# A change to a kernel

A Trainium2 kernel in raw Bass. Each change is traced through the code before it is run; then its result is given, and at the end why.

## The inputs

From the reference program:

~~~python
D_MODEL = 1024
BATCH = 1
SEQ = 256
DEPTH = 1
CHUNK = 64
Q_BLOCK = 128
EPS = 1e-6
FOX_HEADS = 4
FOX_DIM = 128
GDN_HEADS = 4
GDN_DK = 128
GDN_DV = 128
GDN_CONV = 4
SB_HEADS = 4
SB_DIM = 128
MEM_TOKENS = 256
MEM_HEADS = 4
MEM_DIM = 128
D_FF = 2816
FFN_CONV = 3
N_BRANCH = 3
FOX_W = FOX_HEADS * FOX_DIM
GDN_KW = GDN_HEADS * GDN_DK
GDN_VW = GDN_HEADS * GDN_DV
SB_W = SB_HEADS * SB_DIM
MEM_W = MEM_HEADS * MEM_DIM
IN_SPLITS = (
    FOX_W, FOX_W, FOX_W, FOX_HEADS,
    GDN_KW, GDN_KW, GDN_VW, GDN_HEADS, GDN_HEADS, GDN_VW,
    SB_W, SB_W, SB_W,
    N_BRANCH * D_MODEL,
)
N_IN = sum(IN_SPLITS)
RET_WIDTH = D_MODEL // 2
RET_HEADS = 4
RET_HEAD_DIM = RET_WIDTH // RET_HEADS
CONV_WIDTH = D_MODEL - RET_WIDTH
CONV_GROUPS = 8
CONV_K = 3
MIX_WIDTH = RET_WIDTH + CONV_WIDTH
IN_COLS = 4 * RET_WIDTH + 3 * CONV_WIDTH
CHUNK_2 = 128
ROPE_BASE = 10000.0
N_GROUPS = 8
EXPERTS_PER_GROUP = 8
N_EXPERTS = N_GROUPS * EXPERTS_PER_GROUP
TOP_K = 2
MOE_BLOCK = 128
def setup_inputs(seed=0):
    out = dict(first_inputs(seed))
    for name, value in second_inputs(seed + 1).items():
        if name != "x":
            out[name + "_2"] = value
    return out
def setup_inputs(seed=0):
    import zlib
    import numpy as np
    out = dict(_drawn_inputs(seed))
    spreads = {}
    factors = {'fox_qnorm': 5.192,
     'fox_knorm': 7.632,
     'gdn_onorm': 3.56,
     'gate_bias': 8.0,
     'norm_xq': 8.0,
     'norm_mem': 8.0,
     'mq_norm': 8.0,
     'mk_norm': 8.0,
     'ffn_conv_b': 4.565,
     'ret_gn_w_2': 5.577,
     'norm2_w_2': 3.207,
     'router_g_b_2': 8.0,
     'router_e_b_2': 8.0,
     'final_norm_w_2': 2.845}
    for name, (base, spread) in spreads.items():
        noise = np.random.default_rng([zlib.crc32(name.encode()), seed]).standard_normal(out[name].shape)
        drawn = base * np.exp(spread * noise) if base else spread * noise
        out[name] = __import__('jax').numpy.asarray(drawn.astype(out[name].dtype))
    for name, factor in factors.items():
        out[name] = (out[name] * factor).astype(out[name].dtype)
    return out
~~~

## The kernel

This version passes the check below. Parts that the changes do not touch are left out, as marked.

~~~python
from contextlib import ExitStack
import numpy as np
import concourse.bass as bass
from concourse import mybir
ALU = mybir.AluOpType
ACT = mybir.ActivationFunctionType
F32 = mybir.dt.float32
I32 = mybir.dt.int32
BF16 = mybir.dt.bfloat16
F32R = mybir.dt.float32r
AX = mybir.AxisListType.X
P = 128
T = 256
TT = T // P
D = 1024
DC = D // P
H = 4
CHUNK = 64
LEVELS = (1, 2, 4, 8, 16, 32)
FC = 2816 // P
E = 64
CAP = 32
GROUP = 4
NG = E // GROUP
MAXPASS = T // CAP
EPS = 1e-6
SCALE = P ** -0.5
NEG = -1e30
ROWS_W = 64 + H
SLOT = 4096
UNIT = 2048
RAW = 5
HIGH = 3
def columns(*parts):
    at, n = {}, 0
    for name, width in parts:
        at[name] = slice(n, n + width)
        n += width
    return at, n
C1, NC1 = columns(("ident", P), ("ones", 256), ("inv1024", P), ("eps", 1), ("before", P), ("slots", CAP),
                  ("first", E), ("steps", MAXPASS - 1),
                  ("inv128", P), ("tri", P), ("fox_mask", 384), ("sb_neg", 384), ("sb_mask", 384), ("chunk_mask", P),
                  ("levels", P * len(LEVELS)), ("sel", H * 256), ("negsel", H * P), ("reset", T))
C1_EARLY = C1["inv128"].start
C2, NC2 = columns(("rot", P), ("cosq", T), ("sinq", T), ("cosk", T), ("sink", T), ("decay", H * 384))
SM, NSM = columns(("norm_mix", DC), ("norm_xq", DC), ("norm_mem", DC), ("norm_ffn", DC), ("norm1", DC),
# ... lines 47 to 53 stand in the diff
UNITS += ["U0", "U1"]
for _j in range(FC // 2):
    UNITS += [f"U{_c}" for _c in (2 * _j + 2, 2 * _j + 3) if _c < FC] + [f"D{_j}"]
UNITS += [f"{_w}{_u}" for _w in ("q2", "k2", "v2", "gc2", "u2", "gb2", "g2", "o20", "o21") for _u in range(2)]
ORDER = {name: n for n, name in enumerate(UNITS)}
def program(nc, c1_in, c2_in, sm_in, rb_in, x_in, mem_in, dense_in, rows_w_in, router_w_in, final_w_in, experts_in, out):
    with ExitStack() as ctx:
        sems = {}
        def sem(name):
            if name not in sems:
                sems[name] = ctx.enter_context(nc.semaphore(name))
            return sems[name]
        WORDS = 57128
        arena_at = -(-nc.sbuf_base // 32) * 32
        arena = ctx.enter_context(nc.sbuf_tensor("arena", [P, WORDS], F32))
        psum = ctx.enter_context(nc.psum_tensor("psum", [P, 8, 512], F32))
        warm_out = ctx.enter_context(nc.sbuf_tensor("warm_out", [P, 16], F32))
        n_iter_i = ctx.enter_context(nc.sbuf_tensor("n_iter_i", [P, 1], I32))
        def half(v, w=T):
            return v.rearrange("p (a b) -> p a b", b=w)
        def placed(name, at, shape, dtype=F32):
            assert at + int(np.prod(shape)) <= WORDS, (name, at, shape)
            t = nc.alloc_sbuf_tensor_at(name, [P, *shape], dtype, offset=arena_at + 4 * at)
            return t[(slice(None),) * (1 + len(shape))]
        def rounded(name, at, *shape):
            return placed(name, at, shape, F32R)
        def carve(stage, at, *parts):
            tensors = {}
            for name, *shape in parts:
                tensors[name] = placed(f"{stage}_{name}", at, shape)
                at += int(np.prod(shape))
            return tensors, at
        A, FREE = carve("a", 0, ("gdn_qk", H, 2, T), ("gdn_v", H, T), ("kd", 2 * H, 2, P), ("k_in", 2 * H, P),
# ... lines 87 to 90 left out
        w_high = rounded("w_high", RING + RAW * UNIT, HIGH, UNIT)
        RINGS_END = RING + (RAW + HIGH) * UNIT
# ... lines 93 to 95 left out
        c1, sm, rb, x, h, sq = (B[k] for k in ("c1", "sm", "rb", "x", "h", "sq"))
        H_AT = LATE - 3 * DC * T
        h_high, h_low = rounded("h_high", H_AT, DC, T), rounded("h_low", H_AT + DC * T, DC, T)
        AB, _ = carve("a", LATE, ("t", 2 * H, P), ("u", 2 * H, P), ("fox_q", H, T), ("fox_k", H, T), ("fox_v", TT, 512),
                      ("sb_q", H, T), ("sb_k", H, T), ("sb_v", TT, 512), ("gz", H, T), ("v_in", 2 * H, P),
# ... lines 101 to 111 left out
        M_G = LATE + 4 * W4
        m_gained = rounded("m_gained_high", M_G, DC, T), rounded("m_gained_low", M_G + DC * T, DC, T)
# ... lines 114 to 151 left out
        class Banks:
# ... lines 153 to 166 left out
            def wait(self, eng, unit):
                n = self.units[unit]
                eng.wait_ge(*self.full(unit))
                return psum[:, self.banks[n % len(self.banks)], :]
            def release(self, eng, unit):
                eng.sem_inc(sem(f"{self.name}_empty{self.units[unit] % len(self.banks)}"), 1)
            def emptied(self, ins, unit):
                ins.then_inc(sem(f"{self.name}_empty{self.units[unit] % len(self.banks)}"), 1)
        proj = Banks("proj", (0, 1, 2, 3))
# ... lines 176 to 191 left out
        LAST = len(UNITS) - 1
        def place(name):
            return (ORDER[name] - LAST - 1) % RAW
        def loaded(name):
            n = place(name)
            return sem(f"unit_loaded{n}"), 16 * (1 + len([u for u in UNITS[:ORDER[name]] if place(u) == n]))
        def high(name):
            return w_high[:, ORDER[name] % HIGH, :]
        def low(name):
            return w_low[:, place(name), :]
        NORMS = ("mix", "mem", "xq", "ffn", "n1", "n2", "final")
# ... lines 203 to 206 left out
        GAINED = ("mix", "ffn", "n1")
# ... lines 208 to 214 left out
        def _(pe):
# ... lines 216 to 234 left out
            def unit(name, src=HI, ready=None, order=range(DC), by_chunk=False):
                w, seen = parts(name, DC), [0]
                ps = half(proj.fill(pe, name))
                for k, i in [(k, i) for k in order for i in range(2)] if by_chunk else [(k, i) for i in range(2) for k in order]:
                    chunk_ready(ready, k, seen)
                    last = product(ps[:, i, :], chunk_of(w, k, slice(i * P, (i + 1) * P)), chunk_of(src, k, slice(None)),
                                   k == order[0] and not (by_chunk and i), k == order[-1], skip_group_check=by_chunk)
                proj.filled(last, name)
                done[name] = proj.full(name)
# ... lines 244 to 256 left out
                for i in range(2):
                    n = 2 * (u % 2) + i
                    for k in range(H):
                        chunk_ready((ready, lambda k: k + 1) if u == 0 else None, k, seen)
                        last = product(ps[:, i, :], chunk_of(w, k, slice(n * P, (n + 1) * P)), chunk_of(src, k, slice(None)),
                                       k == 0, k == H - 1)
                proj.filled(last, f"{tile}{u}")
                done[name] = proj.full(f"{tile}{u}")
            def mean_square(name, first=0, last=DC):
                ps = aux.fill(pe, f"ms_{name}") if first == 0 else psum[:, 4 + aux.units[f"ms_{name}"] % 4, :]
                for k in range(first, last):
                    pe.wait_ge(sem("squares"), quarter(name, k // 2))
                    ins = mm(ps[:, 0:T], C("inv1024"), sq[:, k, :], start=(k == 0), stop=(k == DC - 1))
                if last == DC:
                    aux.filled(ins, f"ms_{name}")
            def head_sums(name, ready, src, width, weights="inv128", heads=range(H), counted=0):
                for hd in heads:
                    ps = aux.fill(pe, f"{name}{hd}")
                    pe.wait_ge(sem(ready), counted + hd + 1)
                    aux.filled(mm(ps[:, 0:width], C(weights, n=P), src(hd), start=True, stop=True), f"{name}{hd}")
            pe.wait_ge(sem("warm_ready"), 2)
            for _ in range(84):
                mm(psum[:, 7, 0:P], warm_zero, warm_zero, start=True, stop=True)
            ps = half(proj.fill(pe, "gq0"))
            w = [v.rearrange("p (k n) -> p k n", k=DC) for v in (high("gq0"), low("gq0"))]
            for k in range(DC):
                if k % 4 == 0:
                    pe.wait_ge(sem("w_low"), k // 4 + 1)
                pe.wait_ge(sem("gained_low"), gained("mix", k))
                for i in range(2):
                    last = product(ps[:, i, :], chunk_of(w, k, slice(i * P, (i + 1) * P)), chunk_of(m_gained, k, slice(None)),
                                   k == 0 and i == 0, k == DC - 1, skip_group_check=True)
            proj.filled(last, "gq0")
# ... lines 290 to 304 stand in the diff
            pe.wait_ge(sem("late_consts_loaded"), 16)
            pe.wait_ge(sem("gdn_rows"), 1)
            for unit_name, rows_of in (("tok", ((0, 64), (1, 64))), ("tok_beta", ((2, 32),))):
                ps = aux.fill(pe, unit_name)
                for t in range(TT):
                    for j, (row, base) in enumerate(rows_of):
                        o = (len(rows_of) * t + j) * H
                        last = mm(ps[:, o:o + H], A["rows"][base:base + H, row, t * P:(t + 1) * P],
                                  ident[base:base + H, base:base + H], start=True, stop=True)
                aux.filled(last, unit_name)
            for q in range(2):
                ps = half(aux.fill(pe, f"decay{q}"))
                for i in range(2):
                    hd = 2 * q + i
                    last = mm(ps[:, i, :], C("sel", H, hd * 256, P, 64), A["rows"][64:64 + H, 0, :], start=True, stop=True)
# ... lines 320 to 326 stand in the diff
                                       ("v", lambda hd: A["gdn_v"][:, hd, t * P:(t + 1) * P], "gdn_v")):
                    pe.wait_ge(sem(ready), H)
                    ps = aux.fill(pe, f"turn_{nm}{t}")
                    for hd in range(H):
                        last = nc.tensor.transpose(ps[:, hd * P:(hd + 1) * P], src(hd), ident)
                    aux.filled(last, f"turn_{nm}{t}")
            unit("sq1")
            for t in range(TT):
                for q in range(2):
                    ps = half(aux.fill(pe, f"kk{t}{q}"))
                    for i in range(2):
                        hd = 2 * q + i
                        tk = A["gdn_qk"][:, hd, :, t * P:(t + 1) * P]
                        last = mm(ps[:, i, :], tk[:, 1, :], tk, start=True, stop=True)
                    aux.filled(last, f"kk{t}{q}")
            def fox_scores(hd):
                ps = aux.fill(pe, f"fs{hd}")
                if hd == 0:
                    pe.wait_ge(sem("fox_c"), 1)
                pe.wait_ge(sem("fox_normed"), H + hd + 1)
                cs = A["rows"][0:H, 3, :]
                for t, (lo, n) in enumerate(((0, P), (P, T))):
                    o = ps[:, lo:lo + n]
                    mm(o, A["fox_q"][:, hd, t * P:(t + 1) * P], A["fox_k"][:, hd, 0:n], start=True, stop=False)
                    mm(o, C("negsel", H, hd * P, P), cs[:, 0:n], start=False, stop=False)
                    last = mm(o, cs[:, t * P:(t + 1) * P], C("sel", H, hd * 256, n), start=False, stop=True)
                aux.filled(last, f"fs{hd}")
            def fox_turn(hd):
                ps = aux.fill(pe, f"fpt{hd}")
                pe.wait_ge(sem("fox_p"), hd + 1)
                for j in range(3):
                    last = nc.tensor.transpose(ps[:, j * P:(j + 1) * P],
                                               A["s"][:, hd % 2, (0, 128, 256)[j]:(0, 128, 256)[j] + P], ident)
# ... lines 360 to 367 left out
            def sb_scores(hd):
                ps = aux.fill(pe, f"sz{hd}")
                if hd == 0:
                    pe.wait_ge(sem("sb_qkv"), 6)
                q, k = A["sb_q"][:, hd, :], A["sb_k"][:, hd, :]
# ... lines 373 to 461 left out
            for lv in range(len(LEVELS)):
# ... lines 463 to 466 left out
                elif lv < 3:
                    unit_tok(f"sv{lv - 1}")
# ... lines 469 to 732 left out
        def _(act):
            chain = [0]
            ac = nc.scalar.activation
            def link(ins):
                chain[0] += 1
                ins.then_inc(sem("act_chain"), 1)
                act.wait_ge(sem("act_chain"), chain[0])
# ... lines 740 to 744 left out
            def root(unit, out, n=T):
# ... lines 746 to 749 left out
                act.sem_inc(sem("root_ready"), 1)
# ... lines 751 to 762 left out
                    ac(dst[:, k, :], src[:, k, :], ACT.Copy, scale=S_(gain, k)).then_inc(sem("gained_high"), 1)
            w_next = [0]
            def ahead(name, n=HIGH):
                while w_next[0] <= min(ORDER[name] + n, LAST):
                    w = UNITS[w_next[0]]
                    act.wait_ge(*loaded(w))
                    if w_next[0] >= HIGH:
                        act.wait_ge(*done[UNITS[w_next[0] - HIGH]])
                    ac(high(w), raw[:, place(w), :], ACT.Copy).then_inc(sem("w_high"), 1)
                    w_next[0] += 1
            act.dma_start(sm, sm_in).then_inc(sem("small_loaded"), 16)
            act.wait_ge(sem("warm_ready"), 2)
            ac(warm_out[0:1, 0:1], warm_out[0:1, 15:16], ACT.Sqrt)
            warmed[0] += 1
            act.wait_ge(sem("small_loaded"), 16)
            def first_high(hf):
                c = slice(hf * UNIT // 2, (hf + 1) * UNIT // 2)
                act.wait_ge(sem("first_half_loaded") if hf == 0 else loaded(UNITS[0])[0], 16)
                ac(high(UNITS[0])[:, c], raw[:, place(UNITS[0]), c], ACT.Copy).then_inc(sem("w_high"), 1)
            for hf in range(2):
                act.wait_ge(sem(f"x_loaded{hf}"), 16)
                for k in range(hf * DC // 2, (hf + 1) * DC // 2):
                    ac(m_gained[0][:, k, :], x[:, k, :], ACT.Copy, scale=S_("norm_mix", k)).then_inc(sem("gained_high"), 1)
                first_high(hf)
            w_next[0] = 1
            squares("mix", x, lambda q: (sem(f"x_loaded{q // 2}"), 16))
            ahead(UNITS[0], 2)
            act.wait_ge(sem("consts_loaded"), 16)
            root("ms_mix", sq[:, 0, :])
            high_parts("mix", A["h"], h_high)
            cv = lambda ch, tap: S_("gdn_conv", 4 * ch + tap)
            def conv_dst(ch):
                return A["gdn_qk"][:, ch % H, ch // H, :] if ch < 2 * H else A["gdn_v"][:, ch % H, :]
            for nm, first in (("gq", 0), ("gk", H), ("gv", 2 * H)):
                for u in range(2):
                    if nm == "gq":
                        act.wait_ge(sem("up_scaled"), u + 1)
                        ps = A["fox_q"][:, 2 * u:2 * u + 2, :]
                    else:
                        ps = half(proj.wait(act, f"{nm}{u}"))
                    for i in range(2):
# ... lines 804 to 809 stand in the diff
            ac(rw[0:H, 4, :], ps[0:H, 0:T], ACT.Abs, bias=S_("rows", 0, 0, H))
            ac(rw[64:64 + H, 4, :], ps[64:64 + H, 0:T], ACT.Abs, bias=S_("rows", 2, 64, H))
            link(ac(rw[32:32 + H, 2, :], ps[32:32 + H, 0:T], ACT.Sigmoid))
            ac(rw[0:H, 4, :], rw[0:H, 4, :], ACT.Exp, scale=-1.0)
            ac(A["st"][64:64 + H, 30:31], S_("rows", 1, 64, H), ACT.Exp)
            link(ac(rw[64:64 + H, 4, :], rw[64:64 + H, 4, :], ACT.Exp, scale=-1.0))
            ac(rw[0:H, 5, :], rw[0:H, 4, :], ACT.Ln, bias=1.0)
            ac(rw[64:64 + H, 5, :], rw[64:64 + H, 4, :], ACT.Ln, bias=1.0).then_inc(sem("rows_ln"), 1)
            for ch in range(3 * H):
                act.wait_ge(sem("gdn_conv"), ch + 1)
# ... lines 820 to 835 stand in the diff
            ahead("fq1")
            act.wait_ge(sem("gdn_tail"), 1)
            ac(rw[64:64 + H, 1, :], rw[64:64 + H, 1, :], ACT.Exp).then_inc(sem("gdn_rows"), 1)
            for u in range(2):
                ps = proj.wait(act, f"fq{u}")
                proj.emptied(ac(A["fox_q"][:, 2 * u:2 * u + 2, :], half(ps), ACT.Copy), f"fq{u}")
                ahead(f"fq{u}")
            ahead("fk0")
            act.wait_ge(sem("gdn_cols"), 1)
            ac(A["tok"][:, :, 12:16], A["tok"][:, :, 0:4], ACT.Exp).then_inc(sem("gdn_egc"), 1)
            for q in range(2):
                ps = aux.wait(act, f"decay{q}")
                ac(A["eg"][:, 2 * q:2 * q + 2, :], half(ps), ACT.Exp).then_inc(sem("gdn_eg"), 1)
            ahead("fk1")
            for un in range(2 * H):
                act.wait_ge(sem("gdn_expo"), un + 1)
                ac(A["t"][:, un, :], A["t"][:, un, :], ACT.Exp).then_inc(sem("gdn_dt"), 1)
            for u in range(2):
                ps = proj.wait(act, f"fk{u}")
                link(ac(A["fox_k"][:, 2 * u:2 * u + 2, :], half(ps), ACT.Copy))
                proj.release(act, f"fk{u}")
                ahead(f"fk{u}")
            act.wait_ge(sem("gdn_k"), H)
            for hd in range(H):
                ac(sq[:, hd, :], A["fox_q"][:, hd, :], ACT.Square).then_inc(sem("fox_sq"), 1)
            for hd in range(H):
                ac(sq[:, H + hd, :], A["fox_k"][:, hd, :], ACT.Square).then_inc(sem("fox_sq"), 1)
            for j, nm in enumerate("qk"):
                ahead(f"fv{j}")
                for hd in range(H):
                    root(f"fss_{nm}{hd}", sq[:, j * H + hd, :])
            for u in range(2):
                ps = half(proj.wait(act, f"fv{u}"))
                proj.emptied(ac(A["fox_v"][:, :, u * 256:(u + 1) * 256], ps, ACT.Copy), f"fv{u}")
                ahead(f"fv{u}")
            def sb_evac(u):
                nm = ("sq", "sk", "sv")[u // 2]
                ps = half(proj.wait(act, f"{nm}{u % 2}"))
                if nm == "sv":
                    link(ac(A["sb_v"][:, :, (u % 2) * 256:(u % 2 + 1) * 256], ps, ACT.Copy))
                else:
                    c = slice(2 * (u % 2), 2 * (u % 2) + 2)
                    link(ac(A["sb_q" if nm == "sq" else "sb_k"][:, c, :], ps, ACT.Copy, scale=SCALE if nm == "sq" else 1.0))
# ... lines 879 to 885 stand in the diff
                for hd in range(H):
                    un = t * H + hd
                    ac(A["k_in"][:, un, :], ps[:, hd * P:(hd + 1) * P], ACT.Copy, scale=A["tok"][:, t, 16 + hd:17 + hd])
                    last = ac(A["k_tail"][:, un, :], ps[:, hd * P:(hd + 1) * P], ACT.Copy,
                              scale=A["tok"][:, t, 4 + hd:5 + hd])
                aux.emptied(last, f"turn_k{t}")
                ps = aux.wait(act, f"turn_v{t}")
                for hd in range(H):
                    un = t * H + hd
                    last = ac(A["v_in"][:, un, :], ps[:, hd * P:(hd + 1) * P], ACT.Copy,
                              scale=A["tok"][:, t, 8 + hd:9 + hd])
                aux.emptied(last, f"turn_v{t}")
            sb_evac(1)
            sb_evac(2)
            def solve_evac(lv, t):
                ps = aux.wait(act, f"x{lv}{t}")
                if lv == 0:
                    act.wait_ge(sem("fox_normed"), 2 * H)
                for hd in range(H):
                    un = t * H + hd
                    last = ac(A["xx"][:, un, :], ps[:, hd * P:(hd + 1) * P], ACT.Copy,
                              scale=A["tok"][:, t, 8 + hd:9 + hd])
                link(last)
                aux.release(act, f"x{lv}{t}")
                act.sem_inc(sem("gdn_xx"), 1)
            def softmax_exp(buf, st, pre, hd, spans):
                act.wait_ge(sem(f"{pre}_max"), hd + 1)
                for t, (lo, n) in enumerate(spans):
                    last = ac(buf[:, hd % 2, lo:lo + n], buf[:, hd % 2, lo:lo + n], ACT.Exp,
                              bias=st[:, 8 * (hd % 2) + 2 + t:8 * (hd % 2) + 3 + t],
                              accum_out=st[:, 8 * (hd % 2) + 4 + t:8 * (hd % 2) + 5 + t])
                last.then_inc(sem(f"{pre}_exp"), 1)
            FSP = ((0, P), (P, T))
            def turned(name, hd, buf, n, done):
# ... lines 920 to 922 left out
                act.sem_inc(sem(done), 1)
# ... lines 924 to 935 left out
            for lv in range(len(LEVELS)):
                solve_evac(lv, 0)
                solve_evac(lv, 1)
                if lv < 3:
                    sb_evac(3 + lv)
                between()
                between()
            for t in range(TT):
# ... lines 944 to 947 left out
                act.sem_inc(sem("gdn_w"), 1)
# ... lines 949 to 962 left out
            def gates(b, hf, p):
# ... lines 964 to 975 left out
                act.sem_inc(sem("gate"), 1)
# ... lines 977 to 1008 left out
            def mem_keys(u):
# ... lines 1010 to 1013 left out
                act.sem_inc(sem("mem_sq_k"), 2)
# ... lines 1015 to 1022 left out
            for u in range(2):
# ... lines 1024 to 1027 left out
                act.sem_inc(sem("mem_sq_q"), 2)
                ahead(f"mq{u}")
            def mem_values(u):
                ps = half(proj.wait(act, f"mv{u}"))
                proj.emptied(ac(M["v"][:, :, u * 256:(u + 1) * 256], ps, ACT.Copy), f"mv{u}")
# ... lines 1033 to 1039 left out
            def mem_exp(hd):
# ... lines 1041 to 1048 left out
                act.sem_inc(sem("mem_exp"), 1)
# ... lines 1050 to 1068 left out
            def tap(c):
# ... lines 1070 to 1078 left out
                for g in range(2):
                    ch = g * FC + c
                    last = ac(F["y"][:, c % 3, g, :], ps[:, g, :], ACT.Identity, bias=S_("ffn_b", ch),
                              scale=S_("ffn_conv", 3 * ch + 2))
                last.then_inc(sem("ffn_tap"), 1)
                ahead(f"U{c}")
            def silu(c):
                act.wait_ge(sem("ffn_conv"), c + 1)
                ac(F["sa"][:, c % 3, :], F["y"][:, c % 3, 0, :], ACT.Silu).then_inc(sem("ffn_silu"), 1)
# ... lines 1088 to 1097 left out
            def turn_raw(nm, u):
# ... lines 1099 to 1101 left out
                act.sem_inc(sem("raw_qk"), 1)
# ... lines 1103 to 1112 left out
            for u in range(2):
# ... lines 1114 to 1116 left out
                act.sem_inc(sem("ret_v"), 1)
                ahead(f"v2{u}")
            def ret_out(hd):
# ... lines 1120 to 1124 left out
                act.sem_inc(sem("ret_o"), 1)
            for u in range(2):
# ... lines 1127 to 1129 left out
                act.sem_inc(sem("conv_gc"), 1)
# ... lines 1131 to 1143 left out
            for u in range(2):
                act.wait_ge(sem("conv_in"), u + 1)
                for i in range(2):
                    ch = 2 * u + i
                    last = ac(R["cat"][:, H + ch, :], R["gc"][:, ch, :], ACT.Copy, scale=S_("conv2", 3 * ch + 2))
# ... lines 1149 to 1151 left out
            for u in range(2):
# ... lines 1153 to 1155 left out
                act.sem_inc(sem("conv_gb"), 1)
                ahead(f"gb2{u}")
            for u in range(2):
                ps = proj.wait(act, f"g2{u}")
                link(ac(R["g"][:, 2 * u:2 * u + 2, :], half(ps), ACT.Silu))
                proj.release(act, f"g2{u}")
                act.sem_inc(sem("ret_g"), 1)
# ... lines 1163 to 1185 left out
            warm(ACT.Silu)
            act.wait_ge(sem("n_iter"), 1)
            n_iter = act.value_load(n_iter_i[0:1, 0:1], min_val=NG, max_val=NG * MAXPASS)
            with act.Fori(0, n_iter) as i:
                act.wait_ge(sem("xt_lo"), i + 1)
                ac(X["xt"][:, 0:4, :], half(psum[:, 4, :], P), ACT.Copy).then_inc(sem("xt_lo_kept"), 1)
                for j in range(GROUP):
                    q = i * GROUP + (j + 1)
                    act.wait_ge(sem("gate_up"), q)
                    ac(X["sil"], psum[:, GU_BANK[j % 2], 0:P], ACT.Silu).then_inc(sem("e_silu"), 1)
# ... lines 1196 to 1206 left out
        def _(dve):
            V = nc.vector
            chain = [0]
            def link(ins):
                chain[0] += 1
                ins.then_inc(sem("dve_chain"), 1)
                dve.wait_ge(sem("dve_chain"), chain[0])
# ... lines 1214 to 1218 left out
            def normalise(name, src, dst, gain, parts=None):
                rs = sq[:, 0, :]
                inverse_root(rs)
                def low_part(q):
                    c = slice(2 * q, 2 * q + 2)
                    dve.wait_ge(sem("input_high"), quarter(name, q))
                    V.tensor_tensor(parts[1][:, c, :], dst[:, c, :], parts[0][:, c, :].bitcast(F32),
                                    ALU.subtract).then_inc(sem("input_low"), 1)
                for k in range(DC):
                    last = V.scalar_tensor_tensor(dst[:, k, :], src[:, k, :], S_(gain, k), rs, ALU.mult, ALU.mult)
                    last.then_inc(sem("normed"), 1)
                    if parts and k >= 3 and k % 2:
                        low_part(k // 2 - 1)
                if parts:
                    low_part(DC // 2 - 1)
            def split(high_part, low_part, src):
                link(V.tensor_copy(high_part, src))
                return V.tensor_tensor(low_part, src, high_part.bitcast(F32), ALU.subtract)
            H_PARTS = (h_high, h_low)
            def gained_low(name, src, gain, parts, k):
                dve.wait_ge(sem("gained_high"), gained(name, k))
                V.scalar_tensor_tensor(parts[1][:, k, :], src[:, k, :], S_(gain, k), parts[0][:, k, :].bitcast(F32),
                                       ALU.mult, ALU.subtract).then_inc(sem("gained_low"), 1)
            def ffn_low(*ks):
                for k in ks:
                    gained_low("ffn", x, "norm_ffn", f_gained, k)
            def n1_low(*ks):
                for k in ks:
                    gained_low("n1", x, "norm1", r_gained, k)
            w_next = [0]
            def lows(name, n=0):
                while w_next[0] <= min(ORDER[name] + n, LAST):
                    w = UNITS[w_next[0]]
                    dve.wait_ge(sem("w_high"), w_next[0] + 2)
                    V.tensor_tensor(low(w), raw[:, place(w), :], high(w).bitcast(F32),
                                    ALU.subtract).then_inc(sem("w_low"), 1)
                    w_next[0] += 1
            V.memset(warm_zero, 0.0).then_inc(sem("warm_ready"), 1)
            V.memset(warm_out[0:1, :], 1.0).then_inc(sem("warm_ready"), 1)
            dve.wait_ge(sem("small_loaded"), 16)
            def first_low(hf):
                c = slice(hf * UNIT // 2, (hf + 1) * UNIT // 2)
                dve.wait_ge(sem("w_high"), hf + 1)
                V.tensor_tensor(low(UNITS[0])[:, c], raw[:, place(UNITS[0]), c], high(UNITS[0])[:, c].bitcast(F32),
                                ALU.subtract).then_inc(sem("w_low"), 1)
            for hf in range(2):
                dve.wait_ge(sem(f"x_loaded{hf}"), 16)
                for k in range(hf * DC // 2, (hf + 1) * DC // 2):
# ... lines 1267 to 1274 stand in the diff
            nu = 0
            for nm, first in (("gq", 0), ("gk", H), ("gv", 2 * H)):
                for u in range(2):
                    ps = half(proj.wait(dve, f"{nm}{u}"))
                    if nm == "gq":
                        scaled = A["fox_q"][:, 2 * u:2 * u + 2, :]
                        link(V.tensor_tensor(scaled, ps, sq[:, 0:1, :].broadcast_to([P, 2, T]), ALU.mult))
                        proj.release(dve, f"{nm}{u}")
                        dve.sem_inc(sem("up_scaled"), 1)
                        ps = scaled
                    nu += 1
                    dve.wait_ge(sem("gdn_tap"), nu)
                    for s in (1, 2, 3):
                        for i in range(2):
                            ch = first + 2 * u + i
                            o = conv_dst(ch)[:, s:T]
                            ins = V.scalar_tensor_tensor(o, ps[:, i, 0:T - s], S_("gdn_conv", 4 * ch + 3 - s), o,
                                                         ALU.mult, ALU.add)
                            if s == 3:
                                ins.then_inc(sem("gdn_conv"), 1)
                        if s < 3:
                            link(ins)
# ... lines 1297 to 1303 stand in the diff
            rw = A["rows"]
            V.tensor_scalar(rw[0:H, 4, :], ps[0:H, 0:T], S_("rows", 0, 0, H), 0.0, ALU.add, ALU.min)
            link(V.tensor_scalar(rw[64:64 + H, 4, :], ps[64:64 + H, 0:T], S_("rows", 2, 64, H), 0.0, ALU.add, ALU.max))
            V.tensor_tensor(rw[0:H, 4, :], rw[0:H, 4, :], rw[0:H, 5, :], ALU.subtract)
            link(V.tensor_tensor(rw[64:64 + H, 4, :], rw[64:64 + H, 4, :], rw[64:64 + H, 5, :], ALU.add))
            aux.emptied(V.tensor_tensor_scan(rw[0:H, 3, :], C("ones", H), rw[0:H, 4, :], 0.0, ALU.mult, ALU.add), "rows")
            link(V.tensor_scalar(rw[64:64 + H, 4, :], rw[64:64 + H, 4, :], A["st"][64:64 + H, 30:31], -1.0, ALU.mult, ALU.mult))
            dve.sem_inc(sem("fox_c"), 1)
            link(V.tensor_tensor_scan(rw[64:64 + H, 0, :], C("reset", H, base=64), rw[64:64 + H, 4, :], 0.0, ALU.mult, ALU.add))
            g4 = half(rw[64:64 + H, 0, :], CHUNK)
            V.tensor_tensor(half(rw[64:64 + H, 1, :], CHUNK),
                            g4[:, :, CHUNK - 1:CHUNK].broadcast_to([H, T // CHUNK, CHUNK]), g4,
                            ALU.subtract).then_inc(sem("gdn_tail"), 1)
            lows("fk1")
            for hd in range(H):
                if hd == 2:
                    lows("fv0")
                rs = sq[:, 2 * hd:2 * hd + 2, :]
                inverse_root(rs)
                V.scalar_tensor_tensor(A["gdn_qk"][:, hd, 0, :], A["gdn_qk"][:, hd, 0, :], SCALE, rs[:, 0, :],
                                       ALU.mult, ALU.mult)
                V.tensor_tensor(A["gdn_qk"][:, hd, 1, :], A["gdn_qk"][:, hd, 1, :], rs[:, 1, :],
                                ALU.mult).then_inc(sem("gdn_k"), 1)
            ps = aux.wait(dve, "tok")
            aux.emptied(V.tensor_copy(A["tok"][:, :, 0:8], half(ps[:, 0:16], 8)), "tok")
            ps = aux.wait(dve, "tok_beta")
            link(V.tensor_copy(A["tok"][:, :, 8:12], half(ps[:, 0:8], 4)))
            aux.release(dve, "tok_beta")
            dve.sem_inc(sem("gdn_cols"), 1)
            dve.wait_ge(sem("gdn_egc"), 1)
            V.tensor_tensor(A["tok"][:, :, 16:20], A["tok"][:, :, 8:12], A["tok"][:, :, 12:16],
                            ALU.mult).then_inc(sem("gdn_beg"), 1)
            lows("fv1")
# ... lines 1337 to 1355 left out
            def decayed(t):
                for q in range(2):
# ... lines 1358 to 1360 left out
                    for i in range(2):
                        hd = 2 * q + i
                        dt = A["t"][:, 2 * hd + t, :].rearrange("p (a b) -> p a b", a=1).broadcast_to([P, 2, P])
# ... lines 1364 to 1366 left out
            def lm(lv):
                m = C("levels", lo=lv * P, n=P).rearrange("p (a b) -> p a b", a=1).broadcast_to([P, 2 * H, P])
# ... lines 1369 to 1378 left out
            def solve_sub(lv, t, nm):
                ps = half(aux.wait(dve, f"{nm}{lv}{t}"), P)
                o = A[nm][:, t * H:(t + 1) * H, :]
                src = ident.rearrange("p (a b) -> p a b", a=1).broadcast_to([P, H, P]) if lv == 0 else o
                link(V.tensor_tensor(o, src, ps, ALU.subtract))
                aux.release(dve, f"{nm}{lv}{t}")
                dve.sem_inc(sem(f"gdn_{nm}"), 1)
# ... lines 1386 to 1406 left out
            def head_out(unit, hd, dst, done):
# ... lines 1408 to 1410 left out
                dve.sem_inc(sem(done), 1)
# ... lines 1412 to 1441 left out
            def state(n):
# ... lines 1443 to 1452 left out
                dve.sem_inc(sem("gdn_state"), 1)
            def vnew(n):
# ... lines 1455 to 1459 left out
                dve.sem_inc(sem("gdn_vnew"), 1)
# ... lines 1461 to 1466 left out
            def sb_masked(hd):
# ... lines 1468 to 1471 left out
                dve.sem_inc(sem("sb_s"), 1)
            ng = [0]
            def mix(b, hf, p):
# ... lines 1475 to 1491 left out
                dve.sem_inc(sem("gate_used"), 1)
                ng[0] += 1
            sbout = lambda hd: head_out("spv", hd, yc, "yc")
            state(0); lows("ga10"); sb_keep(0); lows("ga11"); sb_keep(1); mix("a", 0, 0); vnew(1); mix("a", 0, 1); sb_masked(0)
            state(1); sb_masked(1); lows("oa_1"); sbout(0); mix("a", 1, 0); lows("gc00"); sbout(1); vnew(2); mix("a", 1, 1)
# ... lines 1497 to 1499 left out
            mix("c", 0, 0); lows("gc11"); mix("c", 0, 1)
            for hd in range(H):
# ... lines 1502 to 1507 left out
                link(V.tensor_tensor(o, o, A["gz"][:, hd, :], ALU.mult))
                split(yb[0][:, hd, :], yb[1][:, hd, :], o).then_inc(sem("yb"), 1)
            mix("c", 1, 0); mix("c", 1, 1)
            lows("gb10")
            mix("b", 0, 0); lows("gb11"); mix("b", 0, 1); lows("ob_1")
            lows("out00"); mix("b", 1, 0); mix("b", 1, 1); lows("out10")
            def residual(names, n=0):
                for nm in names:
# ... lines 1516 to 1519 left out
                    dve.sem_inc(sem("x_added"), 1)
# ... lines 1521 to 1523 left out
            normalise("mem", M["mem"], M["mem"], "norm_mem", hm)
# ... lines 1525 to 1527 left out
            normalise("xq", x, M["mem"], "norm_xq", H_PARTS)
            lows("mv0")
            V.tensor_scalar(M["st"][:, 24:25], S_("mq"), SCALE, None, ALU.mult)
# ... lines 1531 to 1545 left out
            def mem_norm_p(hd):
# ... lines 1547 to 1550 left out
                V.tensor_tensor(o, o, st[:, 6:8].rearrange("p (a b) -> p a b", b=1).broadcast_to([P, TT, T]),
# ... lines 1552 to 1564 left out
            normalise("ffn", x, M["mem"], "norm_ffn", H_PARTS)
            def scaled(c):
                ps = half(proj.wait(dve, f"up{c}"))
                link(V.tensor_tensor(F["up"][:, c, :, :], ps, sq[:, 0:1, :].broadcast_to([P, 2, T]), ALU.mult))
                proj.release(dve, f"up{c}")
                dve.sem_inc(sem("up_scaled"), 1)
# ... lines 1571 to 1573 left out
            def taps(c):
                ps = half(proj.wait(dve, f"up{c}")) if c >= 2 else F["up"][:, c, :, :]
                dve.wait_ge(sem("ffn_tap"), c + 1)
                for s in (1, 2):
                    for g in range(2):
                        ch = g * FC + c
                        o = F["y"][:, c % 3, g, s:T]
                        last = V.scalar_tensor_tensor(o, ps[:, g, 0:T - s], S_("ffn_conv", 3 * ch + 2 - s), o,
# ... lines 1582 to 1585 left out
                dve.sem_inc(sem("ffn_conv"), 1)
# ... lines 1587 to 1592 left out
            for c in range(FC + 1):
# ... lines 1594 to 1597 left out
                if c < FC - 1:
                    lows(f"U{c}", HIGH)
# ... lines 1600 to 1602 left out
            for b in range(4):
# ... lines 1604 to 1607 left out
                dve.sem_inc(sem("x_added"), 1)
# ... lines 1609 to 1612 left out
            normalise("n1", x, R["cat"], "norm1", H_PARTS)
# ... lines 1614 to 1619 left out
            def rotary(nm):
                cos, sin = (R["c2"][:, C2[f"{f}{nm}"]].rearrange("p (a b) -> p a b", a=1).broadcast_to([P, 2, T])
                            for f in ("cos", "sin"))
                for q in range(2):
# ... lines 1624 to 1629 left out
                    dve.sem_inc(sem("ret_qk"), 1)
# ... lines 1631 to 1634 left out
            def ret_decay(hd):
# ... lines 1636 to 1641 left out
                dve.sem_inc(sem("ret_p"), 1)
# ... lines 1643 to 1647 left out
            def conv_in(u):
# ... lines 1649 to 1653 left out
                dve.sem_inc(sem("conv_in"), 1)
            conv_in(0)
            for hd in range(H):
# ... lines 1657 to 1660 left out
                dve.sem_inc(sem("ret_d"), 1)
# ... lines 1662 to 1664 left out
            for u in range(2):
                dve.wait_ge(sem("conv_tap"), u + 1)
                for s in (1, 2):
                    for i in range(2):
                        ch = 2 * u + i
                        o = R["cat"][:, H + ch, s:T]
                        last = V.scalar_tensor_tensor(o, R["gc"][:, ch, 0:T - s], S_("conv2", 3 * ch + 2 - s), o,
# ... lines 1672 to 1703 left out
            dve.sem_inc(sem("zeroed"), 1)
# ... lines 1705 to 1708 left out
            dve.sem_inc(sem("n2_factor"), 1)
# ... lines 1710 to 1716 left out
            dve.sem_inc(sem("group_max"), 1)
# ... lines 1718 to 1727 left out
            for t in range(TT):
                oh = X["one_g"][:, t, :].rearrange("p (a b) -> p a b", b=1).broadcast_to([P, 8, 8])
# ... lines 1730 to 1743 left out
            for t in range(TT):
                oh = X["one_g"][:, t, :].rearrange("p (a b) -> p a b", b=1).broadcast_to([P, 8, 8])
                ee = r[:, t, 56:64].rearrange("p (a b) -> p a b", a=1).broadcast_to([P, 8, 8])
# ... lines 1747 to 1757 left out
            dve.sem_inc(sem("ranked"), 1)
            def places(g0):
                for t in range(TT):
                    rk = X["rank"][:, t, bass.ds(g0, GROUP)]
                    last = V.tensor_tensor(half(X["s"][:, t, :], CAP),
                                           C("slots").rearrange("p (a b) -> p a b", a=1).broadcast_to([P, GROUP, CAP]),
                                           rk.rearrange("p (a b) -> p a b", b=1).broadcast_to([P, GROUP, CAP]),
                                           ALU.is_equal)
                last.then_inc(sem("placed"), 1)
            def gated(g0):
                for t in range(TT):
                    gt = X["gate"][:, t, bass.ds(g0, GROUP)]
                    s = X["s"][:, t, :].rearrange("p (a r c) -> p a r c", a=GROUP, r=1).broadcast_to([P, GROUP, 4, CAP])
                    last = V.tensor_tensor(X["sg"][:, t, :].rearrange("p (a r c) -> p a r c", a=GROUP, r=4), s,
                                           gt.rearrange("p (a r c) -> p a r c", r=1, c=1).broadcast_to([P, GROUP, 4, CAP]),
# ... lines 1773 to 1790 left out
            for t in range(TT):
                oh = X["one_g"][:, t, :].rearrange("p (a b) -> p a b", b=1).broadcast_to([P, 8, 8])
                ee = r[:, t, 40:48].rearrange("p (a b) -> p a b", a=1).broadcast_to([P, 8, 8])
# ... lines 1794 to 1823 left out
        def _(sp):
            for hf in range(2):
# ... lines 1826 to 1828 left out
                sp.dma_start(raw[:, place(UNITS[0]), c], dense_in[0][:, c]).then_inc(
                    sem("first_half_loaded") if hf == 0 else loaded(UNITS[0])[0], 16)
# ... lines 1831 to 1840 left out
            for n, name in enumerate(UNITS):
                if n >= RAW:
                    sp.wait_ge(*done[UNITS[n - RAW]])
# ... lines 1844 to 1866 left out
            sp.wait_ge(*done[UNITS[LAST - RAW + 2]])
            load_down(0, 0)
            sp.wait_ge(*done[UNITS[LAST]])
# ... lines 1870 to 1896 left out
def constants():
# ... lines 1898 to 1937 left out
    put(c2, C2, "cosq", cos * SCALE)
    put(c2, C2, "sinq", sin * SCALE)
# ... lines 1940 to 1949 left out
def kernel(**inputs):
# ... lines 1951 to 1962 left out
    for name, key in (("norm_mix", "norm_mix"), ("norm_xq", "norm_xq"), ("norm_mem", "norm_mem"), ("norm_ffn", "norm_ffn"),
# ... lines 1964 to 1976 left out
    for name, width in (("fq", 512), ("fk", 512), ("fv", 512), ("ff", 4), ("gq", 512), ("gk", 512), ("gv", 512), ("gb", 4),
                        ("ga", 4), ("gz", 512), ("sq", 512), ("sk", 512), ("sv", 512), ("gate", 3072)):
# ... lines 1979 to 1984 left out
    dense = np.empty((len(UNITS), P, UNIT), f32)
# ... lines 1986 to 1990 left out
    for name in ("gq", "gk", "gv", "gz", "fq", "fk", "fv", "sq", "sk", "sv"):
# ... lines 1992 to 2012 left out
    rb = np.ascontiguousarray(np.broadcast_to(
        np.concatenate([a["router_g_b_2"][0], a["router_e_b_2"][0].reshape(-1)])[None, :], (P, 72)))
    final_w = np.ascontiguousarray(np.broadcast_to(a["final_norm_w_2"].reshape(1, D), (P, D)).astype(f32))
# ... lines 2016 to 2036 left out
~~~

## The check

Each version is built for the chip and then run in the instruction-level simulator with its race detector on. The run must end, and the outputs must be finite and agree with the reference within bounds. A version can fail by a data race, a semaphore race, a deadlock, NaN or inf, wrong values, a read of memory that it has not written, or a refusal by the build. The simulator fills memory that was never written with NaN and refuses most reads of bytes that still belong to an earlier tile. The race detector takes semaphore waits and drains, with what follows from them, as order. Queue order serves between TensorE's matmuls and transposes, except in the row-tile case below; on another engine it does not order a compute instruction's write after an earlier compute instruction's read, whatever the distance. It also counts as data races, when nothing orders them, two engines on one PSUM bank and 32-partition quadrant, reads included; two matmuls from different row tiles of one tiling mode into one bank and quadrant; and two Pool instructions in which different Q7 cores both read or both write the same 16 partitions, the cores being counted from each operand's start partition. A wait on an engine's compute instruction covers its earlier compute instructions. Most reads of SBUF or PSUM bytes last written under another tensor's name are refused, padding included.

## Change 1, to the kernel above

~~~diff
--- before.py
+++ after.py
@@ -47,7 +47,8 @@
                   ("norm2", DC), ("final", DC), ("fox_q", 1), ("fox_k", 1), ("gdn_o", 1), ("mq", 1), ("mk", 1),
                   ("ret_gn", H), ("gate_b", 3 * DC), ("gdn_conv", 48), ("ffn_conv", 6 * FC), ("ffn_b", 2 * FC),
                   ("conv2", 12), ("rows", 3))
-UNITS = [f"{_w}{_u}" for _w in ("gq", "gk", "gv", "gz", "fq", "fk", "fv", "sq", "sk", "sv") for _u in range(2)]
+UNITS = ["gq0", "gq1", "sq0", "gk0", "gk1", "gz0", "gv0", "gz1", "gv1"]
+UNITS += [f"{_w}{_u}" for _w in ("fq", "fk", "fv", "sq", "sk", "sv") for _u in range(2) if f"{_w}{_u}" != "sq0"]
 for _b in "acb":
     UNITS += [f"g{_b}00", f"g{_b}01", f"o{_b}_0", f"g{_b}10", f"g{_b}11", f"o{_b}_1"]
 UNITS += [f"{_w}{_u}" for _w in ("out0", "out1", "mk", "mq", "mv", "mo_") for _u in range(2)]
@@ -290,15 +291,15 @@
             done["gq0"] = proj.full("gq0")
             pe.wait_ge(sem("consts_loaded"), 16)
             mean_square("mix")
-            unit("gq1", m_gained)
+            unit("gq1", m_gained); unit("sq0", m_gained)
             unit("gk0", HI, split_input("mix")); unit("gk1")
-            unit("gv0"); unit("gv1")
+            unit("gz0"); unit("gv0")
+            unit("gz1"); unit("gv1")
             pe.wait_ge(sem("rows_w_loaded"), 16)
             ps = aux.fill(pe, "rows")
             for k in range(DC):
                 last = mm(ps[0:ROWS_W, 0:T], A["rows_w"][:, k, :], A["h"][:, k, :], start=(k == 0), stop=(k == DC - 1))
             aux.filled(last, "rows")
-            unit("gz0"); unit("gz1")
             unit("fq0"); unit("fq1")
             head_sums("gss", "gdn_sq", lambda hd: sq[:, 2 * hd:2 * hd + 2, :].rearrange("p a b -> p (a b)"), 512, "ones")
             unit("fk0"); unit("fk1")
@@ -320,7 +321,6 @@
                 aux.filled(last, f"decay{q}")
             unit_tok("fv0"); unit_tok("fv1")
             head_sums("fss_q", "fox_sq", lambda hd: sq[:, hd, :], T)
-            unit("sq0")
             head_sums("fss_k", "fox_sq", lambda hd: sq[:, H + hd, :], T, counted=H)
             for t in range(TT):
                 for nm, src, ready in (("k", lambda hd: A["gdn_qk"][:, hd, 1, t * P:(t + 1) * P], "gdn_k"),
@@ -804,6 +804,12 @@
                         ch = first + 2 * u + i
                         last = ac(conv_dst(ch), ps[:, i, :], ACT.Copy, scale=cv(ch, 3))
                     last.then_inc(sem("gdn_tap"), 1)
+                    if nm + str(u) in ("gk1", "gv0"):
+                        gz = int(nm == "gv")
+                        ahead(f"{nm}{u}")
+                        ps = proj.wait(act, f"gz{gz}")
+                        proj.emptied(ac(A["gz"][:, 2 * gz:2 * gz + 2, :], half(ps), ACT.Silu), f"gz{gz}")
+                        ahead(f"gz{gz}")
                     ahead(f"{nm}{u}")
             ps = aux.wait(act, "rows")
             rw = A["rows"]
@@ -820,16 +826,12 @@
                 ins = ac(conv_dst(ch), conv_dst(ch), ACT.Silu)
                 ins.then_inc(sem("gdn_silu" if ch < 2 * H else "gdn_v"), 1)
                 if ch in (2 * H - 1, 3 * H - 1):
-                    ahead(f"gz{ch // (3 * H - 1)}")
+                    ahead(f"fq{ch // (3 * H - 1)}")
             for hd in range(H):
                 act.wait_ge(sem("gdn_silu"), H + hd + 1)
                 if hd == 0:
                     act.wait_ge(sem("normed"), chunks("mix"))
                 ac(sq[:, 2 * hd:2 * hd + 2, :], A["gdn_qk"][:, hd, :, :], ACT.Square).then_inc(sem("gdn_sq"), 1)
-            for u in range(2):
-                ps = proj.wait(act, f"gz{u}")
-                proj.emptied(ac(A["gz"][:, 2 * u:2 * u + 2, :], half(ps), ACT.Silu), f"gz{u}")
-                ahead(f"gz{u}")
             ahead("fq0")
             for hd in range(H):
                 root(f"gss{hd}", sq[:, 2 * hd:2 * hd + 2, :], 512)
@@ -879,7 +881,6 @@
                 proj.release(act, f"{nm}{u % 2}")
                 act.sem_inc(sem("sb_qkv"), 1)
                 ahead(f"{nm}{u % 2}")
-            sb_evac(0)
             act.wait_ge(sem("gdn_beg"), 1)
             for t in range(TT):
                 ps = aux.wait(act, f"turn_k{t}")
@@ -1267,8 +1268,9 @@
                     gained_low("mix", x, "norm_mix", m_gained, k)
                 first_low(hf)
             w_next[0] = 1
+            lows("sq0")
+            normalise("mix", x, A["h"], "norm_mix", H_PARTS)
             lows("gk0")
-            normalise("mix", x, A["h"], "norm_mix", H_PARTS)
             V.tensor_scalar(A["st"][:, 24:25], S_("fox_q"), SCALE, None, ALU.mult)
             def conv_dst(ch):
                 return A["gdn_qk"][:, ch % H, ch // H, :] if ch < 2 * H else A["gdn_v"][:, ch % H, :]
@@ -1297,7 +1299,13 @@
                     dve.wait_ge(sem("gdn_conv"), 2 * nu)
                     if nm != "gq":
                         proj.release(dve, f"{nm}{u}")
-                    lows(f"{nm}{u}", HIGH)
+                    if nm + str(u) == "gq1":
+                        ps = half(proj.wait(dve, "sq0"))
+                        link(V.scalar_tensor_tensor(A["sb_q"][:, 0:2, :], ps, SCALE, sq[:, 0:1, :].broadcast_to([P, 2, T]),
+                                                    ALU.mult, ALU.mult))
+                        proj.release(dve, "sq0")
+                        dve.sem_inc(sem("sb_qkv"), 1)
+                    lows({"gq0": "gk1", "gq1": "gz0", "gk0": "gv0", "gk1": "gz1", "gv0": "gv1", "gv1": "fq1"}[f"{nm}{u}"])
             dve.wait_ge(sem("late_consts_loaded"), 16)
             ps = aux.wait(dve, "rows")
             dve.wait_ge(sem("rows_ln"), 1)
~~~

### Trace

1. The diff, hunk by hunk.
 - UNITS: the order becomes gq0 0, gq1 1, sq0 2, gk0 3, gk1 4, gz0 5, gv0 6, gz1 7, gv1 8, fq0 9, fq1 10, fk0 11, and so on. The count of units is unchanged, while `place` (mod 5) and `high` (mod 3) slots move for the shifted units.
 - PE: sq0 runs from `m_gained` after gq1; gz0 and gz1 interleave with gv0 and gv1; the old sq0 and gz calls go. Proj banks are cycled in the new order.
 - ACT: the gz evacuations move into the conv loop after gk1 and gv0; `ahead("gz..")` becomes `ahead("fq..")`; the old gz loop and `sb_evac(0)` are removed.
 - DVE: `lows("sq0")` comes before `normalise("mix")` and `lows("gk0")` after it; sq0 is evacuated into `A["sb_q"]` after gq1, with `sb_qkv` +1; the look-ahead of `lows` becomes a table.

2. The order of units against the PE issue order. PE issues gq0, gq1, sq0, gk0, gk1, gz0, gv0, gz1, gv1, (rows), fq0, fq1, fk0, fk1, fv0, fv1, sq1. That equals UNITS index for index, so `done[...]` and the bank numbers rise together. gq0 to gk0 take banks 0 to 3, and gk1 takes bank 0 again after gq0 is released. Nothing is crossed here.

3. High casts on ACT, run by hand. `first_high` gives w_high two increments for unit 0. Then `w_next[0] = 1` and `ahead(UNITS[0], 2)`, whose loop is `while w_next[0] <= min(ORDER[name] + n, LAST)`, with bound 0 + 2 = 2. It casts units 1 (gq1) and 2 (sq0), neither waiting on `done` because both are below HIGH. w_high now stands at 2 + 2 = 4, and w_next is 3.
 Next come `root("ms_mix", ...)` and `high_parts("mix", ...)`, then the conv loop. Its first trip, nm = "gq", u = 0, begins with `act.wait_ge(sem("up_scaled"), u + 1)`, that is up_scaled >= 1. Only after the two tap copies does it reach `ahead("gq0")`, bound 0 + 3 = 3, which casts gk0 (unit 3) and takes w_high to 5.

4. Low parts on DVE, run by hand. After `first_low`, `w_next[0] = 1`. `lows("sq0")` has bound 2: unit 1 waits w_high >= 3 and unit 2 waits w_high >= 4. Both are met by step 3, so w_low advances and PE can run gq1 and sq0. `normalise("mix", ...)` then runs, giving `normed` and the low parts against the high parts that ACT makes in `high_parts`. This pairing has ACT producing each high part while DVE supplies `normed`, as before.

5. Question: is the w_high count that `lows("gk0")` needs available at that point? The bound is ORDER["gk0"] = 3, with w_next = 3. The line `dve.wait_ge(sem("w_high"), w_next[0] + 2)` becomes w_high >= 5. The fifth increment belongs to the cast of unit 3. By step 3 that cast is issued in `ahead("gq0")`, after ACT has passed up_scaled >= 1.
 The producer of up_scaled = 1 is `dve.sem_inc(sem("up_scaled"), 1)` in the DVE loop `for nm, first in (("gq", 0), ...)`, first trip. It stands after `lows("gk0")` in DVE program order. DVE therefore waits for ACT's cast of gk0, and ACT waits for DVE's first scaling of gq0.

6. Could something else break the circle? The other printed increment of up_scaled is in the feed-forward `scaled(c)`, also on DVE and far later. w_high is incremented only in `first_high` and `ahead` among the printed lines. The bodies of `squares`, `root` and `high_parts` are partly left out; the helper printed beside them increments `gained_high`, and `ahead` itself is defined after them. No printed call of `ahead` lies between `ahead(UNITS[0], 2)` and the up_scaled wait.
 PE cannot help either: its gk0 product needs w_low for unit 3, and PE signals neither semaphore. The engines are independent instruction streams that meet only through semaphores, as the Trainium skill's big picture of the architecture states, so a wait on each side holds for ever.

7. Was the same line safe before? With the old list gk0 was index 2, so `lows("gk0")` asked for w_high >= 4, exactly what `ahead(UNITS[0], 2)` supplies. Inserting sq0 at index 2 moved gk0 to 3 while the ACT prologue still stops at 2. The constant agrees with the old code and disagrees with the new by one.

8. The remaining table, briefly, as if the wait were passed. gq0 → gk1 (4) needs w_high 6, from ACT's `ahead("gq1")`, bound 4. ACT reaches that only after up_scaled >= 2, which DVE increments in the gq1 trip, after `lows("gk1")` at the end of the gq0 trip. The same inversion thus appears a second time.
 gq1 → gz0 (5) needs w_high 7, from `ahead("gk0")`, after ACT sees proj gk0 full. PE's gk0 needs only unit 3's low part, so that one closes.

9. The sq0 evacuation: `A["sb_q"][:, 0:2, :]` is written by DVE from PSUM and SBUF and linked before `sb_qkv` +1. The scale is SCALE times the root factor in `sq[:, 0:1, :]`, consistent with sq0 having used unnormalised `m_gained`. One PSUM tensor input is within the VectorE limit. Whether `sb_q` overlaps `m_gained` rests on left-out widths. The release on proj is in order. ACT's gz silu writes `A["gz"]` and empties its bank by `emptied`; this opens nothing visible. All of it lies after the blocked wait.

10. Weighing. The circle of step 5 is fixed by program order on ACT and DVE, independent of timing, and is reached before any of the moved evacuations run. Nothing printed earlier races: gq1 and sq0 use `m_gained` and slots 1 and 2, both fresh. The forecast is a hang, with DVE stopped at w_high >= 5 while the semaphore stays at 4, ACT stopped at up_scaled >= 1, and PE waiting for the low part of gk0.

Verdict before the run: it deadlocks (chance of passing: 3 in 100).

### Result

The version deadlocked.

~~~text
DeadlockException: Deadlock detected!
simulate(): machine quiescent with 10 timeline(s) still parked — deadlock:
  Core 0: DVE waits for ACT, ACT waits for DVE.
  The program has branches, so an instruction said to be still to come may never run.
  Core 0: DVE is stuck at I-8071 (TensorTensor, kernel.py:1254): w_high (Sem200) is 4 and must be >= 5. ACT I-6637 (Activation, kernel.py:771) would add 1, but comes 3 instructions after I-6633, where ACT is stuck; 97 more instructions would add to it.
  Core 0: ACT is stuck at I-6633 (Activation, kernel.py:805): up_scaled (Sem209) is 0 and must be >= 1. DVE I-8077 (EventSemaphore, just before kernel.py:1293) would add 1, but comes 4 instructions after I-8071, where DVE is stuck; 3 more instructions would add to it.
  Core 0: PL is stuck at I-10277 (EventSemaphore): barrier_Pool_Activation_PE_DVE_SP_gather (Sem96) is 0 and must be >= 4. SP I-10274 (Drain, just after kernel.py:1903) would add 1, but comes 142 instructions after I-9958, where SP is stuck; 3 more instructions would add to it.
  Core 0: PE is stuck at I-436 (EventSemaphore, just before kernel.py:222): w_low (Sem101) is 4 and must be >= 5. DVE I-807
~~~

## Trying a fix

Steps 5 and 8 found it: DVE's `lows("gk0")` is stuck with w_high 4 below 5, ACT with up_scaled 0 below 1; PE's line is cut. The `gq0` table entry repeats the inversion at w_high 6. Each low part must follow the scaling that releases its cast.

~~~diff
--- before.py
+++ after.py
@@ -1271,5 +1271,4 @@
             lows("sq0")
             normalise("mix", x, A["h"], "norm_mix", H_PARTS)
-            lows("gk0")
             V.tensor_scalar(A["st"][:, 24:25], S_("fox_q"), SCALE, None, ALU.mult)
             def conv_dst(ch):
@@ -1306,5 +1305,5 @@
                         proj.release(dve, "sq0")
                         dve.sem_inc(sem("sb_qkv"), 1)
-                    lows({"gq0": "gk1", "gq1": "gz0", "gk0": "gv0", "gk1": "gz1", "gv0": "gv1", "gv1": "fq1"}[f"{nm}{u}"])
+                    lows({"gq0": "gk0", "gq1": "gk1", "gk0": "gv0", "gk1": "gz1", "gv0": "gv1", "gv1": "fq1"}[f"{nm}{u}"])
             dve.wait_ge(sem("late_consts_loaded"), 16)
             ps = aux.wait(dve, "rows")
~~~

After the first scaling, `ahead("gq0")` supplies w_high 5 for `gk0`; after the second, `ahead("gq1")` supplies 6 for `gk1`. The `gk0` trip then takes `gz0` and `gv0` against counts 7 and 8, and later entries stay within ACT's casts. Both `gz` waits follow low parts already asked for. The remaining risk is an overlap of the earlier `sb_q` or `gz` writes, whose layout is partly left out, or a count in a left-out line. Chance of passing: 84 in 100.

The patched version passed the check.

The pass confirms that both inversions are gone in the simulator; the patched version was not run on a chip, and neither edit was tested alone. It cures the fault. It gives up the earlier low parts of `gk0`, `gk1` and `gz0`, each now one trip later. The move of `gz0` was not needed: by the code, its wait at w_high 7 closes in the `gq1` trip too once `gk0` and `gk1` are mended. By the printed code, bound 4 in ACT's prologue `ahead` would also serve (not run).

## Why change 1 failed

The rule: a wait can end only if enough of its increments do not depend on that same wait having ended. Before the change the look-aheads matched: in the loop DVE's `lows(f"{nm}{u}", HIGH)` and ACT's `ahead` with its default `HIGH` reached the same unit, so DVE asked for no cast beyond that trip. The Trainium skill's hang page names unsatisfiable semaphore waits as a cause of hangs, so a chip would hang too (not run).

The trace in hindsight. The forecast was right. Step 5 decided it, on the count in step 3.

Step 8 named a second inversion, which the failing run never reached. The patched version moves both low parts in one patch, so its pass does not show the second inversion by itself; that rests on the code.

Step 6 rested partly on left-out bodies of `squares` and `high_parts`; the message, which places the next `w_high` increment after ACT's stuck wait, supports it. Step 9 left open whether `A["sb_q"]` overlaps `m_gained`; the patched version keeps that write, and the check found no fault in it.

To carry over. When a unit is inserted into an ordered list whose look-ahead on one engine is a fixed number, recompute the semaphore value each other engine asks for by name, and check that the increment it needs does not depend, directly or through other engines, on something that the asking engine does only after that wait.
